# A change to a kernel

A Trainium2 kernel in raw Bass. Each change is traced through the code before it is run; then its result is given, and at the end why.

## The inputs

From the reference program:

~~~python
D_MODEL = 1024
BATCH = 1
SEQ = 256
DEPTH = 1
PLE_DIM = 256
MLA_HEADS = 8
QK_NOPE_DIM = 64
QK_ROPE_DIM = 32
V_HEAD_DIM = 64
Q_LORA_RANK = 384
KV_LORA_RANK = 256
ROPE_THETA = 10000.0
Q_BLOCK = 128
CONV_CHANNELS = 512
CONV_WIDTH = 31
MLA_WIDTH = MLA_HEADS * V_HEAD_DIM
D_MIX = MLA_WIDTH + CONV_CHANNELS
IN_PROJ_DIM = Q_LORA_RANK + KV_LORA_RANK + QK_ROPE_DIM + 2 * CONV_CHANNELS
D_FF = 2816
FFN_CONV_WIDTH = 3
NORM_EPS = 1e-6
DEPTH_2 = 2
CHUNK = 64
N_META = 16
DIFF_HEADS = 4
DIFF_HEAD_DIM = 64
DIFF_V_DIM = 2 * DIFF_HEAD_DIM
FOX_HEADS = 8
FOX_HEAD_DIM = 64
DIFF_QK_W = DIFF_HEADS * 2 * DIFF_HEAD_DIM
DIFF_V_W = DIFF_HEADS * DIFF_V_DIM
FOX_W = FOX_HEADS * FOX_HEAD_DIM
EVEN_IN_W = 2 * DIFF_QK_W + DIFF_V_W + 3 * FOX_W + FOX_HEADS
EVEN_MIX_W = DIFF_V_W + FOX_W
RET_HEADS = 4
RET_QK_DIM = D_MODEL // RET_HEADS
RET_V_DIM = 2 * RET_QK_DIM
RET_QK_W = RET_HEADS * RET_QK_DIM
RET_V_W = RET_HEADS * RET_V_DIM
RET_IN_W = 2 * RET_QK_W + 2 * RET_V_W
def setup_inputs(seed=0):
    out = dict(first_inputs(seed))
    for name, value in second_inputs(seed + 1).items():
        if name != "x":
            out[name + "_2"] = value
    return out
def setup_inputs(seed=0):
    import zlib
    import numpy as np
    out = dict(_drawn_inputs(seed))
    spreads = {}
    factors = {'g_q_a': 4.571,
     'g_kv_a': 3.035,
     'conv_b': 3.192,
     'conv_ln_b': 17.382,
     'ffn_dw_b': 8.0,
     'g_ple': 3.215,
     'diff_lambda_2': 5.55,
     'diff_subln_g_2': 35.53,
     'conv_ln_g': 2.726}
    for name, (base, spread) in spreads.items():
        noise = np.random.default_rng([zlib.crc32(name.encode()), seed]).standard_normal(out[name].shape)
        drawn = base * np.exp(spread * noise) if base else spread * noise
        out[name] = __import__('jax').numpy.asarray(drawn.astype(out[name].dtype))
    for name, factor in factors.items():
        out[name] = (out[name] * factor).astype(out[name].dtype)
    return out
~~~

## The kernel

This version passes the check below. Parts that the changes do not touch are left out, as marked.

~~~python
from contextlib import ExitStack
import numpy as np
import concourse.bass as bass
from concourse import mybir
F32 = mybir.dt.float32
F32R = mybir.dt.float32r
I32 = mybir.dt.int32
ALU = mybir.AluOpType
ACT = mybir.ActivationFunctionType
AX = mybir.AxisListType
P = 128
D = 1024
KD = D // P
N1 = 256
META = 16
N2 = N1 + META
HEADS, NOPE, ROPE, VDIM = 8, 64, 32, 64
# ... lines 18 to 24 left out
RH, RQK, RV = 4, 256, 512
CHUNK = 64
# ... lines 27 to 29 left out
SC1 = QHEAD ** -0.5
SC2 = 64 ** -0.5
NEG = -1.0e30
TOK = [(0, 80), (80, 128), (208, 64)]
# ... lines 34 to 40 stand in the diff
CHUNK_END = []
_p = _e = 0
for _name, _nc, _np in STAGES:
    C0[_name], P0[_name], E0[_name], PER[_name] = len(CHUNK_END), _p, _e, max(1, _nc // _np)
    _n = max(_nc, _np)
# ... lines 46 to 51 stand in the diff
def starts(rows):
    at, out = 0, {}
    for name, n in rows:
        out[name] = at
        at += n
    return out, at
R1AT, R1N = starts(ROWS1)
R2AT, R2N = starts(ROWS2)
UNITS = [(t, True, h, m) for t in (2, 1, 0) for h in range(4) for m in range(2)] + \
# ... lines 61 to 72 stand in the diff
    def up(self, by=1):
        self.n = self.n + by
        return self.n
def wait(eng, sem, value):
    if not isinstance(value, int) or value > 0:
        eng.wait_ge(sem, value)
def repeat(eng, turns, body):
    body(0)
    with eng.Fori(1, turns) as i:
        body(i)
def is_first(i):
    return isinstance(i, int) and i == 0
def at(i, n=1):
    return bass.ds(i, n)
def build(nc, a, out):
    with ExitStack() as ctx:
# ... lines 89 to 100 left out
        e_mem = sb("e_mem", [P, KD * N1])
        e = e_mem[:, :].rearrange("p (k n) -> p k n", k=KD)
        rw = e_mem[:, 0:4 * N2].rearrange("p (k n) -> p k n", k=4)
        sq = sb("sq", [P, 2, N2])
# ... lines 105 to 111 left out
        ta = sb("ta", [P, 2, N2])
        tb = sb("tb", [P, 2, N2])
        b_col = sb("b_col", [P, 4])
        ra = sb("ra", [P, 4, N2])
        fa = sb("fa", [P, 4, N2])
        ident = sb("ident", [P, P])
# ... lines 118 to 131 left out
        class Arena:
            def __init__(self):
                self.at = arena0
            def __call__(self, name, shape, dt=F32):
                size = 4 * int(np.prod(shape[1:]))
                t = nc.alloc_sbuf_tensor_at(name, shape, dt, offset=self.at)
                self.at += 32 * ((size + 31) // 32)
                return t
        m1 = Arena()
# ... lines 141 to 168 left out
        f1 = Arena()
        fh = f1("fh", [P, FT2, N2], F32R)
        fl = f1("fl", [P, FT2, N2], F32R)
        xr_at = f1.at
        xrh = f1("xrh", [P, KD, N2 + 2], F32R)
        xrl = f1("xrl", [P, KD, N2 + 2], F32R)
        gt = nc.alloc_sbuf_tensor_at("gt", [P, 2, 2 + N1], F32, offset=xr_at)
        e1 = Arena()
        qs = e1("qs", [P, 16, N2], F32R)
        ks = e1("ks", [P, 16, N2], F32R)
        ql = nc.alloc_sbuf_tensor_at("ql", [P, KD, N2], F32R, offset=y_at)
        ve = e1("ve", [P, 3, 1024])
        fg = e1("fg", [8, 4, N2])
        fgs = e1("fgs", [104, N2], F32R)
# ... lines 183 to 193 stand in the diff
        r2_at = r1.at
        rv = r1("rv", [P, 3, RH * RV])
        rs = r1("rs", [P, 2, 3, N2])
        rsq = r1("rsq", [P, 2, N2])
        r_rstd = r1("r_rstd", [P, N2])
        decay = r1("decay", [P, 4, 3, N2])
        r2 = Arena()
        r2.at = r2_at
# ... lines 202 to 208 stand in the diff
        ps = [ctx.enter_context(nc.psum_tensor(f"ps{b}", [P, 512], F32)) for b in range(8)]
        raw_landed = [sem("raw_landed0"), sem("raw_landed1")]
        w_hi_ready, w_lo_ready = sem("w_hi_ready"), sem("w_lo_ready")
        mm_done = sem("mm_done")
# ... lines 213 to 228 left out
        u_s_done, u_max, u_exp, u_alone, u_pn, u_t_done, u_pT, u_pv, u_ohi, u_o = (sem(n) for n in ("u_s_done", "u_max", "u_exp", "u_alone", "u_pn", "u_t_done", "u_pT", "u_pv", "u_ohi", "u_o"))
        gv_scaled, t0_ready, t1_ready, taps_ready, ge_ready, f_mul, f_hi, f_ready = (sem(n) for n in ("gv_scaled", "t0_ready", "t1_ready", "taps_ready", "ge_ready", "f_mul", "f_hi", "f_ready"))
        sig_ready = sem("sig_ready")
        qk_hi, q_twice, qk_ready, ve_ready, fb_done, fz_ready, fl_ready = (sem(n) for n in ("qk_hi", "q_twice", "qk_ready", "ve_ready", "fb_done", "fz_ready", "fl_ready"))
        sel_ready, cum_ready, cum_hi, cum_lo = (sem(n) for n in ("sel_ready", "cum_ready", "cum_hi", "cum_lo"))
        lam_sum, lam_exp, lam_one, lam_done, lam_ready = (sem(n) for n in ("lam_sum", "lam_exp", "lam_one", "lam_done", "lam_ready"))
        oasq_ready, oastat, oarstd, oan, oa_hi, oa_lo, gain_ready, u_inv = (sem(n) for n in ("oasq_ready", "oastat", "oarstd", "oan", "oa_hi", "oa_lo", "gain_ready", "u_inv"))
        relu_ready = sem("relu_ready")
        rqk_ready, rv_ready, rs_done, rs_ready, ro_done, ro_ready, rsq_ready, rstat, r_rstd_ready, ron_ready = (sem(n) for n in ("rqk_ready", "rv_ready", "rs_done", "rs_ready", "ro_done", "ro_ready", "rsq_ready", "rstat", "r_rstd_ready", "ron_ready"))
# ... lines 238 to 243 left out
        def f32(ap):
            return ap.bitcast(F32)
# ... lines 246 to 248 left out
        X_A, X_QKV, X_FFN, X_PLE, X_B, X_LN0, X_LN1, X_RET, X_LN2 = 0, 8, 13, 21, 29, 37, 45, 53, 61
        ALL, LAST = slice(0, N2), slice(META, N2)
# ... lines 251 to 255 left out
        def _(sp):
# ... lines 257 to 268 left out
            def columns(c, slot, w, kt, col, n=256):
                half = (kt + 1) // 2
                d, s = view(slot, kt, n), rows(w, kt)[:, :, at(col, n)]
                load(c, slot, (d[:, 0:half], s[:, 0:half]), (d[:, half:kt], s[:, half:kt]))
            def loop(name, count, w, kt):
                c = C0[name]
                def turn(i):
                    for u in range(2):
                        columns(c + 2 * i + u, (c + u) % 2, w, kt, 256 * (2 * i + u))
                repeat(sp, count // 2, turn)
            def deep(name, w, depth):
# ... lines 280 to 282 left out
                def turn(i):
                    for u in range(2):
                        for j, kt in enumerate(kts):
                            k = n * u + j
                            columns(c + 2 * n * i + k, (c + k) % 2, w[8 * j * P:(8 * j + kt) * P, :], kt, 256 * (2 * i + u))
# ... lines 288 to 315 left out
            columns(C0["ple"], C0["ple"] % 2, a["w_ple_proj"][0], 2, 0, D)
            def gate_up(i):
                for u in range(2):
                    c = C0["gate_up"] + u
                    d, col = view(c % 2, KD, 256), at(P * (2 * i + u), P)
                    load(c + 2 * i, c % 2, (d[:, :, 0:P], rows(a["w_ffn_gate"][0], KD)[:, :, col]),
                         (d[:, :, P:2 * P], rows(a["w_ffn_up"][0], KD)[:, :, col]))
            repeat(sp, FT // 2, gate_up)
# ... lines 324 to 334 stand in the diff
            deep("ffn_down0", a["ffn_w2_2"][0], FT2)
            rw = a["ret_w_in_2"][0]
            loop("ret_qk", 8, rw[:, 0:2048], KD)
            loop("ret_v", 8, rw[:, 2048:4096], KD)
            loop("ret_g", 8, rw[:, 4096:6144], KD)
# ... lines 340 to 342 left out
            for n in range(4):
                half, t = n // 2, n % 2
# ... lines 345 to 349 left out
        def _(pool):
# ... lines 351 to 360 left out
            def sums(n, values=None, cols=slice(0, N1)):
                for k in range(KD):
                    pool.wait_ge(sq_ready, KD * n + k + 1)
                    if k == 0:
                        wait(pool, stat_ready, n)
# ... lines 366 to 438 left out
                def turn(i):
                    for u in range(4):
                        m = 4 * i + u
                        pool.wait_ge(relu_ready, base - FT + m + 1)
                        pool.wait_ge(f_ready, base + m - 3)
                        nc.gpsimd.tensor_tensor(fa[:, u, cols], ra[:, u, cols], ra[:, u, cols], ALU.mult).then_inc(f_mul, 1)
                        if u % 2 == 1 and not (is_first(i) and u == 1):
                            for back in (3, 2):
                                low(m - back, (u - back) % 4)
# ... lines 448 to 465 left out
        def _(act):
# ... lines 467 to 476 left out
            def split_at(c):
                if c < CHUNKS:
                    split_hi(c % 2, c // 2, CHUNK_END[c - 2] if c >= 2 else 0)
            def split_in(name, i, per, k):
                c = C0[name] + 2 + k
                split_hi(c % 2, c // 2 + per // 2 * i, CHUNK_END[c - 2] + per * i)
# ... lines 483 to 658 left out
            for k in range(KD):
                act.wait_ge(h_ready, k + 1)
                A(xh[:, k, 0:N1], h[:, k, META:], ACT.Copy).then_inc(xh_ready, 1)
            nc.scalar.preload_act_table(ACT.Sigmoid)
            for j in range(4):
                p = P0["ple_gate"] + j
                act.wait_ge(mm_done, E0["ple_gate"] + j + 1)
                for m in range(2):
                    k = 2 * j + m
                    wait(act, h_ready, KD + k - 3 if k >= 4 else 0)
                    ins = A(ra[:, k % 4, 0:N1], ps[2 * (p % 2) + m][:, 0:N1], ACT.Sigmoid)
                    ins.then_inc(sig_ready, 1)
                split_at(C0["ple_gate"] + j + 2)
                for m in range(2):
# ... lines 673 to 690 stand in the diff
            link(A(fg[:, 2, :], fg[:, 1, :], ACT.Exp, scale=-1.0))
            A(fg[:, 3, :], fg[:, 2, :], ACT.Ln, bias=eps[0:8, 2:3]).then_inc(fl_ready, 1)
            act.wait_ge(cum_ready, 1)
            act.wait_ge(sel_ready, 3)
            for r0 in (0, 64):
# ... lines 696 to 703 stand in the diff
                    act.wait_ge(u_max, i + 1)
                    if i >= P2:
                        if i - P2 in ORDER:
                            act.wait_ge(u_t_done, ORDER[i - P2] + 1)
                        else:
                            act.wait_ge(u_pn, ORDER[i - P2 + 1] + 1)
                    A(p2[0:n, i % P2, 0:w], s2[0:n, i % 2, 0:w], ACT.Exp, bias=small[0:n, i, 1:2], scale=-1.0,
                      accum_out=small[0:n, i, 2:3]).then_inc(u_exp, 1)
                if i >= T_LAG and i - T_LAG in ORDER:
                    t, diff, hd, m = UNITS[i - T_LAG]
                    o = ORDER[i - T_LAG]
                    nq = TOK[t][1]
                    act.wait_ge(u_t_done, o + 1)
# ... lines 717 to 723 stand in the diff
                    o = ORDER[i - V_LAG]
# ... lines 725 to 731 stand in the diff
                        A(xh[:, 4 + hd // 2, q0:q0 + nq], ps[2 + g % 2][:, 0:nq], ACT.Copy).then_inc(u_ohi, 1)
            def diff_norm(n):
                if n in (0, 2, 4, 6):
                    hd = n // 2
                    act.wait_ge(u_ohi, 12)
                    A(oasq[:, hd, :], oa[:, hd, :], ACT.Square).then_inc(oasq_ready, 1)
                if n - 2 in (0, 2, 4, 6):
                    hd = (n - 2) // 2
                    act.wait_ge(oastat, hd + 1)
                    wait(act, oarstd, hd)
                    link(A(lnv[:, :], ps[1][:, 0:N2], ACT.Ln, bias=eps[:, 0:1], scale=1.0 / P))
                    A(oasq[:, hd, :], lnv[:, :], ACT.Exp, scale=-0.5).then_inc(oarstd, 1)
                if n - 5 in (0, 2, 4, 6):
# ... lines 745 to 766 stand in the diff
                            act.wait_ge(tile_ready, TILES[n] + k + 1)
                            A(xrh[:, k, cols], y[:, k, cols], ACT.Copy, scale=c1("ln_g_2", KD * j + k)).then_inc(xh_ready, 1)
                    for k in (2 * i, 2 * i + 1):
                        squares(n, k, y[:, k, cols], cols)
                    split_at(C0[name] + per * i + per - 1 + 2)
            def ffn_up(name, base, j, cols):
                def turn(i):
                    for u in range(2):
                        split_in(name, i, 2, u)
                        if u == 0 and is_first(i):
                            layer_stats(S_LN + j, j, cols)
                        for m in range(2):
                            t = 4 * i + 2 * u + m
                            act.wait_ge(raw_ready, base - FT + (16 if j else 0) + t + 1)
                            A(ra[:, 2 * u + m, cols], rw[:, 2 * u + m, cols], ACT.Relu, bias=b_col[:, 2 * u + m:2 * u + m + 1]).then_inc(relu_ready, 1)
                        if not (is_first(i) and u == 0):
                            for m in range(2):
                                high(4 * i + 2 * u + m - 2, 2 - 2 * u + m)
                    layer_apply(j, i, cols)
                def high(t, slot):
                    act.wait_ge(f_mul, base + t + 1)
                    A(fh[:, at(t), cols], fa[:, slot, cols], ACT.Copy).then_inc(f_hi, 1)
# ... lines 789 to 794 left out
            for c in range(8):
# ... lines 796 to 799 left out
                for m in range(2):
                    slot = 2 * (c % 2) + m
# ... lines 802 to 841 left out
        def _(dve):
# ... lines 843 to 852 left out
            def split_at(c):
                if c < CHUNKS:
                    split_lo(c, c % 2)
            def split_in(name, i, per, k):
                c = C0[name] + 2 + k
                split_lo(c + per * i, c % 2)
# ... lines 859 to 1048 left out
            def gate_up(i):
# ... lines 1050 to 1084 left out
            def residual(n, name, per, j, x0, cols):
                def columns(i):
                    if i > 0:
                        return
                    if j < 3:
                        dve.wait_ge(gb_hi, j + 1)
                        for c, gain in enumerate(("ln_g_2", "ln_b_2")):
                            r0 = R1AT[gain] + KD * j
                            V.tensor_tensor(xrl[:, :, N2 + c], col1[:, r0:r0 + KD], f32(xrh[:, :, N2 + c]), ALU.subtract)
                    if j > 0:
                        dve.wait_ge(hn_ready, KD * j)
                def put(k, bank):
                    V.scalar_tensor_tensor(y[:, k, cols], h[:, k, cols], ALPHA, bank[:, 0:size(cols)], ALU.mult, ALU.add).then_inc(tile_ready, 1)
# ... lines 1098 to 1103 left out
            for j in range(4):
                for k in (2 * j, 2 * j + 1):
                    dve.wait_ge(sig_ready, k + 1)
                    V.tensor_tensor(ta[:, k % 2, 0:N1], ra[:, k % 4, 0:N1], e[:, k, :], ALU.mult).then_inc(post_ready, 1)
                    dve.wait_ge(post_ready, 2 * KD + k + 1)
                    V.tensor_tensor(h[:, k, META:], h[:, k, META:], ta[:, k % 2, 0:N1], ALU.add).then_inc(h_ready, 1)
# ... lines 1110 to 1142 stand in the diff
            link(V.scalar_tensor_tensor(fg[:, 1, :], fg[:, 0, :], 0.0, fg[:, 3, :], ALU.min, ALU.subtract))
            link(V.tensor_tensor_scan(fg[:, 2, :], ones_row[:, :], fg[:, 1, :], 0.0, ALU.mult, ALU.add))
            V.tensor_scalar(fg[:, 0, :], fg[:, 2, :], -1.0 / SC2, None, ALU.mult).then_inc(cum_ready, 1)
            dve.wait_ge(cum_hi, 2)
            for r0 in (0, 64):
                V.tensor_tensor(fgs[r0 + 32:r0 + 40, :], fg[:, 0, :], f32(fgs[0:8, :]), ALU.subtract).then_inc(cum_lo, 1)
# ... lines 1149 to 1163 stand in the diff
                    t, diff, hd, m = UNITS[u]
                    n, w = TOK[t][1], SEEN[t]
                    pu, inv = p2[0:n, u % P2, 0:w], small[0:n, u, 3:4]
                    dve.wait_ge(u_exp, u + 1)
                    link(V.reciprocal(inv, small[0:n, u, 2:3]))
                    if diff and m == 1:
                        link(V.tensor_tensor(inv, inv, neg_lam[0:n, :], ALU.mult))
                        dve.wait_ge(u_alone, ORDER[u] + 1)
                        V.scalar_tensor_tensor(pu, pu, inv, p2[0:n, (u - 1) % P2, 0:w], ALU.mult, ALU.add).then_inc(u_pn, 1)
                    else:
                        V.tensor_scalar(pu, pu, inv, None, ALU.mult).then_inc(u_alone if diff else u_pn, 1)
                if i >= V_LAG + LOW_LAG:
                    t, diff, hd, m = UNITS[i - V_LAG - LOW_LAG]
                    if not diff and hd % 2 == 1:
                        g = 12 + (ORDER[i - V_LAG - LOW_LAG] - 12) // 2
                        q0, nq = TOK[t]
                        dve.wait_ge(u_ohi, g + 1)
                        V.tensor_tensor(xl[:, 4 + hd // 2, q0:q0 + nq], ps[2 + g % 2][:, 0:nq], f32(xh[:, 4 + hd // 2, q0:q0 + nq]),
                                        ALU.subtract).then_inc(u_o, 1)
            sub_gain = small[:, 63, 0:1]
            V.tensor_scalar(sub_gain, c2("diff_subln_g_2", 0), 1.0 - LAM_INIT, None, ALU.mult).then_inc(gain_ready, 1)
            def diff_norm(n):
                if n - 3 in (0, 2, 4, 6):
                    hd = (n - 3) // 2
                    dve.wait_ge(gain_ready, 1)
                    dve.wait_ge(oarstd, hd + 1)
                    V.scalar_tensor_tensor(oa[:, hd, :], oa[:, hd, :], sub_gain, oasq[:, hd, :], ALU.mult, ALU.mult).then_inc(oan, 1)
                if n - 6 in (0, 2, 4, 6):
# ... lines 1192 to 1201 stand in the diff
                V.scalar_tensor_tensor(var[:, cols], ps[4][:, 0:size(cols)], 1.0 / D, musq[:, cols], ALU.mult, ALU.subtract).then_inc(var_ready, 1)
                dve.wait_ge(rstd_ready, n + 1)
            def layer_apply(n, j, k, cols):
                V.tensor_tensor(y[:, at(k), cols], y[:, at(k), cols], mu[:, cols], ALU.add).then_inc(sub_ready, 1)
                dve.wait_ge(sub_ready, KD * j + k + 1)
                V.tensor_tensor(y[:, at(k), cols], y[:, at(k), cols], rstd[:, n % 3, cols], ALU.mult).then_inc(norm_ready, 1)
            def raw_tiles(event, bank, slot, n, done, used, cols):
                w = size(cols)
                dve.wait_ge(mm_done, event)
                wait(dve, raw_ready, done)
                for m in range(2):
                    V.scalar_tensor_tensor(ta[:, m, cols], mu[:, cols], ps[bank + m][:, w:w + 1], ps[bank + m][:, 0:w], ALU.mult, ALU.add).then_inc(raw_sub, 1)
                wait(dve, *used)
# ... lines 1215 to 1217 left out
                for m in range(2):
                    dve.wait_ge(raw_sub, done + m + 1)
                    V.tensor_tensor(rw[:, slot + m, cols], ta[:, m, cols], rstd[:, n % 3, cols], ALU.mult).then_inc(raw_ready, 1)
            def ffn_up(name, base, j, cols):
                raw0 = base + (16 if j else 0)
                def turn(i):
                    for u in range(2):
                        if u == 0 and is_first(i):
                            layer_var(S_LN + j, j, cols)
                        t = 4 * i + 2 * u
                        raw_tiles(E0[name] + 2 * i + u + 1, 2 * ((P0[name] + u) % 2), 2 * u, S_LN + j, raw0 + t, (relu_ready, base + t - 2), cols)
                        split_in(name, i, 2, u)
                    layer_apply(S_LN + j, j, i, cols)
# ... lines 1231 to 1235 left out
            for c in range(8):
                if c == 0:
                    layer_var(S_LN + 1, 1, ALL)
                raw_tiles(E0["ret_qk"] + c + 1, 2 * ((P0["ret_qk"] + c) % 2), 2 * (c % 2), S_LN + 1, FT2 + 2 * c, (rqk_ready, 2 * c - 2),
                          LAST if c < 4 else ALL)
                split_at(C0["ret_qk"] + c + 2)
                for k in RET_TILES[c]:
# ... lines 1243 to 1249 stand in the diff
                    hd, st = u // 3, u % 3
                    t0, sn = TOK[st]
                    dve.wait_ge(rs_done, u + 1)
# ... lines 1253 to 1264 left out
            def ret_gate(i):
                for u in range(2):
                    for m in range(2):
# ... lines 1268 to 1271 left out
                        V.tensor_tensor(fa[:, 2 * u + m, LAST], ra[:, 2 * u + m, LAST], o_tiles[:, at(t), LAST], ALU.mult).then_inc(y_mul, 1)
# ... lines 1273 to 1280 left out
            for n in range(4):
                half, t = n // 2, n % 2
# ... lines 1283 to 1285 left out
        def _(pe):
            T = nc.tensor
            rows_x, rows_q, rows_r, rows_f, rows_g = (xh, xl), (qxh, qxl), (xrh, xrl), (fh, fl), (gh, gl)
            def three(dst, w, x, first, last):
                T.matmul(dst, w[0], x[0], start=first, stop=False)
                T.matmul(dst, w[0], x[1], start=False, stop=False)
                return T.matmul(dst, w[1], x[0], start=False, stop=last)
            def tile(slot, at0, n):
                return whi[:, slot, at0:at0 + n], wlo[:, slot, at0:at0 + n]
            def product(c, slot, outs, x, at_x, cols, kt=KD, k0=0, first=True, last=True, ready=None, order=None):
                order = order or range(kt)
                halves = 0
                for n, k in enumerate(order):
                    half = 1 if (k + 1) * cols <= CH // 2 else 2
# ... lines 1300 to 1311 left out
            def x_from(base):
                return lambda k: pe.wait_ge(x_ready, base + k + 1)
            def f_from(base):
                return lambda k: pe.wait_ge(f_ready, base + k + 1)
            def outputs(name, turns, at_x, x, ready, free, per_pair, behind=None, first=0):
                def turn(i):
                    for u in range(2):
                        j = first + 2 * i + u
                        wait(pe, free, per_pair(j - 2))
                        start = u == 0 and is_first(i)
                        product(C0[name] + j, (C0[name] + u) % 2, pair(name, u, size(at_x)), x, at_x, 256,
                                ready=ready if start else None).then_inc(mm_done, 1)
                        if start and behind is not None:
                            behind()
                repeat(pe, turns, turn)
# ... lines 1327 to 1456 left out
            T.matmul(ps[6][:, 0:1], ones[0:1, :], lam_s[:, 4:5], start=True, stop=True).then_inc(lam_done, 1)
            outputs("mix_out", 2, TOK1, rows_x, mixed, tile_ready, lambda j: TILES[S_MIX] + 2 * j + 2 if not isinstance(j, int) or j >= 0 else 0)
            pe.wait_ge(p_ready, 1)
            pe.wait_ge(w_lo_ready, 2 * (C0["ple"] + 1))
            for j in range(4):
# ... lines 1462 to 1466 left out
                ins.then_inc(mm_done, 1)
# ... lines 1468 to 1473 left out
            for j in range(4):
                pe.wait_ge(tile_ready, TILES[S_FFN] + 2 * j - 2)
                for q, kt in enumerate(kts):
                    c = C0["down"] + 3 * j + q
                    product(c, c % 2, pair("down", j, N1), rows_f, TOK1, 256, kt=kt, k0=8 * q, first=q == 0, last=q == 2,
                            ready=f_from(0) if j == 0 else None).then_inc(mm_done, 1)
                if j == 1:
# ... lines 1481 to 1511 stand in the diff
                    ins = T.matmul(s, ql[r, unit // 2, q0:q0 + n], ks[r, unit, 0:w], start=False, stop=diff)
                    if not diff:
                        pe.wait_ge(cum_lo, 2)
# ... lines 1515 to 1556 stand in the diff
            def even_mix(k):
                pe.wait_ge(oa_lo, k + 1) if k < 4 else pe.wait_ge(u_o, 12)
            for j in range(4):
                wait(pe, tile_ready, TILES[S_LN] + 2 * (j - 1) if j >= 2 else 0)
                product(C0["even_out"] + j, (C0["even_out"] + j) % 2, pair("even_out", j, N2), rows_x, ALL, 256,
                        ready=even_mix if j == 0 else None).then_inc(mm_done, 1)
            def raw(cols):
                return slice(cols.start, N2 + 2)
            def mlp(j, layer, x0, raw0, hidden0, cols):
                outputs(f"ffn_up{layer}", FT2 // 4, raw(cols), rows_r, x_from(x0), raw_out,
                        lambda t: raw0 + t + 1 if not isinstance(t, int) or t >= 0 else 0, behind=lambda: stat(S_LN + j, cols))
                pe.wait_ge(raw_out, raw0 + FT2 // 2)
                outputs_deep(f"ffn_down{layer}", S_LN + j + 1, cols, rows_f, FT2, f_from(hidden0))
            mlp(0, 0, X_LN0, 0, FT, ALL)
            raw_from = lambda j: FT2 // 2 + j + 1
            outputs("ret_qk", 2, raw(LAST), rows_r, x_from(X_LN1), raw_out, raw_from, behind=lambda: stat(S_LN + 1, ALL))
# ... lines 1573 to 1579 stand in the diff
                for st in range(3):
                    u = 3 * hd + st
                    t0, sn = TOK[st]
                    wait(pe, rs_ready, u - 1)
                    tq = max(t0, META)
                    for kt in range(2):
                        ins = T.matmul(ps[4 + u % 2][0:sn, tq:N2], rqk[:, hd, 2 + kt, t0:t0 + sn], rqk[:, hd, kt, tq:N2], start=kt == 0, stop=kt == 1)
                    ins.then_inc(rs_done, 1)
            def ret_stat(n):
                hd = n // 4
                pe.wait_ge(rsq_ready, n + 1)
                wait(pe, r_rstd_ready, hd - 1)
                T.matmul(ps[hd % 2][:, 0:N1], ones[:, :], rsq[:, n % 2, LAST], start=n % 4 == 0, stop=n % 4 == 3).then_inc(rstat, 1)
            ret_scores(0)
            for hd in range(RH):
# ... lines 1595 to 1597 left out
                for q in range(4):
                    n = 4 * hd + q
                    wait(pe, ro_ready, n - 1)
# ... lines 1601 to 1624 left out
def constants():
    c = {"c_ident": np.eye(P)}
    rot = np.zeros((QHEAD, QHEAD))
    half = ROPE // 2
# ... lines 1629 to 1632 left out
    row, col = np.arange(P)[:, None], np.arange(P)[None, :]
    c["c_mask1"] = np.concatenate([np.zeros((P, P)), np.where(col <= row, 0.0, NEG)], axis=1)
    pos = np.arange(N2)
    chunk = (pos + CHUNK - META) // CHUNK
    mask2, alibi, decay = np.zeros((P, 3, N2)), np.zeros((P, 4, 3, N2)), np.zeros((P, 4, 3, N2))
    for t, (q0, n) in enumerate(TOK):
# ... lines 1639 to 1641 left out
        for hd in range(4):
# ... lines 1643 to 1660 left out
~~~

## The check

Each version is built for the chip and then run in the instruction-level simulator with its race detector on. The run must end, and the outputs must be finite and agree with the reference within bounds. A version can fail by a data race, a semaphore race, a deadlock, NaN or inf, wrong values, a read of memory that it has not written, or a refusal by the build. The simulator fills memory that was never written with NaN and refuses most reads of bytes that still belong to an earlier tile.

## Change 1, to the kernel above

~~~diff
--- before.py
+++ after.py
@@ -34,7 +34,8 @@
 SEEN = [80, 208, 272]
 CH = 2048
 STAGES = [("qkv_in", 3, 3), ("conv_in", 4, 4), ("q", 2, 4), ("kv", 1, 5), ("mix_out", 4, 4), ("ple", 1, 4),
-          ("gate_up", 22, 22), ("down", 12, 4), ("ple_gate", 4, 4), ("even_qk", 8, 8), ("even_v", 4, 4),
+          ("gate_up", 22, 22), ("down", 12, 4), ("ple_gate", 4, 4), ("even_dqk", 4, 4), ("even_v0", 2, 2),
+          ("even_fqk", 4, 4), ("even_v1", 2, 2),
           ("even_out", 4, 4), ("ffn_up0", 16, 16), ("ffn_down0", 16, 4), ("ret_qk", 8, 8), ("ret_v", 8, 8),
           ("ret_g", 8, 8), ("ret_out", 8, 4), ("ffn_up1", 16, 16), ("ffn_down1", 16, 4)]
 C0, P0, E0, PER = {}, {}, {}, {}
@@ -46,6 +47,7 @@
     CHUNK_END += [_e + (_n * (j + 1)) // _nc if _name != "kv" else _e + _n for j in range(_nc)]
     _p, _e = _p + _np, _e + _n
 CHUNKS = len(CHUNK_END)
+assert P0["even_dqk"] % 2 == P0["even_v0"] % 2 == P0["even_fqk"] % 2 == 0
 ROWS1 = [("g_mix_post", 8), ("g_ffn_pre", 8), ("g_ffn_post", 8), ("g_ple", 8), ("ln_g_2", 32), ("ln_b_2", 32)]
 ROWS2 = [("ffn_dw_w", 66), ("ffn_dw_b", 22), ("conv_b", 4), ("conv_ln_g", 4), ("conv_ln_b", 4), ("g_q_a", 3), ("g_kv_a", 2),
          ("diff_subln_g_2", 1)]
@@ -61,12 +63,13 @@
         [(t, False, h, 0) for t in (2, 1, 0) for h in range(8)]
 OUTS = [i for i, (t, d, h, m) in enumerate(UNITS) if not d or m == 1]
 ORDER = {i: n for n, i in enumerate(OUTS)}
-SBANK = (4, 5, 0)
-T_LAG, V_LAG = 3, 5
-LOW_LAG, AHEAD = 1, 1
-EARLY = 2
-NORM = 24 + V_LAG
+T_LAG, V_LAG = 4, 6
+LOW_LAG = 1
+DIFF = 24
+NORM = DIFF + V_LAG
 P2, PT2 = 4, 3
+def score_bank(i):
+    return 4 + i % 2 if i < DIFF else (4, 5, 0)[i % 3]
 class Count:
     def __init__(self, n=0):
         self.n = n
@@ -183,11 +186,9 @@
         sel = e1("sel", [104, 8], F32R)
         alibi = e1("alibi", [P, 4, 3, N2])
         mask2 = e1("mask2", [P, 3, N2])
-        e2 = Arena()
-        e2.at = xr_at
-        s2, p2 = ta, ra
-        oa = e2("oa", [P, 4, N2])
-        pt2 = e2("pt2", [P, PT2, 3, P])
+        s2, p2, oa = ta, ra, rw
+        pt2 = [mem.rearrange("p (k n) -> p k n", k=3) for mem in
+               (e_mem[:, 4 * N2:4 * N2 + 3 * P], e_mem[:, 4 * N2 + 3 * P:4 * N2 + 6 * P], sq[:, :, :].rearrange("p k n -> p (k n)")[:, 0:3 * P])]
         oasq = fa
         r1 = Arena()
         rqk = r1("rqk", [P, RH, 4, N2])
@@ -202,7 +203,7 @@
         gh = r2("gh", [P, 16, N2], F32R)
         gl = r2("gl", [P, 16, N2], F32R)
         otok = nc.alloc_sbuf_tensor_at("otok", [P, 2, D], F32, offset=arena0)
-        for area in (m1, f1, e2):
+        for area in (m1, f1):
             assert area.at <= nc.sbuf_usable_end, (area.at, nc.sbuf_usable_end)
         for area in (e1, r1, r2):
             assert area.at <= xr_at, (area.at, xr_at)
@@ -324,11 +325,8 @@
             deep("down", a["w_ffn_down"][0], FT)
             loop("ple_gate", 4, a["w_ple_gate"][0], KD)
             ew = a["even_w_in_2"][0]
-            for j, col in enumerate([0, 256, 512, 768, 1536, 1792, 2048, 2304]):
-                c = C0["even_qk"] + j
-                columns(c, c % 2, ew, KD, col)
-            for j, col in enumerate([1024, 1280, 2560, 2816]):
-                c = C0["even_v"] + j
+            for j, col in enumerate([0, 256, 512, 768, 1024, 1280, 1536, 1792, 2048, 2304, 2560, 2816]):
+                c = C0["even_dqk"] + j
                 columns(c, c % 2, ew, KD, col)
             loop("even_out", 4, a["even_w_out_2"][0], KD)
             loop("ffn_up0", 16, a["ffn_w1_2"][0], KD)
@@ -673,18 +671,17 @@
                     k = 2 * j + m
                     act.wait_ge(h_ready, KD + k + 1)
                     A(xrh[:, k, 0:N2], h[:, k, :], ACT.Copy).then_inc(xh_ready, 1)
-            def even_qk(i):
-                for c in range(4):
-                    act.wait_ge(mm_done, E0["even_qk"] + 4 * i + c + 1)
-                    for m in range(2):
-                        s0 = 8 * i + 2 * (2 * (c % 2) + m)
-                        bank = ps[2 * ((P0["even_qk"] + c) % 2) + m]
-                        for half in range(2):
-                            r = slice(64 * half, 64 * half + 64)
-                            ins = A((qs if c < 2 else ks)[r, at(s0 + half), :], bank[r, 0:N2], ACT.Copy)
-                        ins.then_inc(qk_hi, 1)
-                    split_in("even_qk", i, 4, c)
-            repeat(act, 2, even_qk)
+            def qk_high(c, turn, chunk):
+                act.wait_ge(mm_done, CHUNK_END[chunk])
+                for m in range(2):
+                    s0 = 8 * turn + 2 * (2 * (c % 2) + m)
+                    for half in range(2):
+                        r = slice(64 * half, 64 * half + 64)
+                        ins = A((qs if c % 4 < 2 else ks)[r, s0 + half, :], ps[2 * (c % 2) + m][r, 0:N2], ACT.Copy)
+                    ins.then_inc(qk_hi, 1)
+            for c in range(4):
+                qk_high(c, 0, C0["even_dqk"] + c)
+                split_at(C0["even_dqk"] + c + 2)
             nc.scalar.preload_act_table_set("natural_log_exp_and_others")
             act.wait_ge(fz_ready, 1)
             link(A(fg[:, 1, :], fg[:, 0, :], ACT.Abs))
@@ -696,8 +693,8 @@
                 A(fgs[r0:r0 + 8, :], fg[:, 0, :], ACT.Copy).then_inc(cum_hi, 1)
             def even_unit(i):
                 diff_norm(i - NORM)
-                if i == EARLY + 6:
-                    split_at(C0["even_v"] + 5)
+                if i == DIFF + 4:
+                    split_at(C0["even_out"] + 1)
                 if i < len(UNITS):
                     t, diff, hd, m = UNITS[i]
                     n, w = TOK[t][1], SEEN[t]
@@ -717,7 +714,7 @@
                     wait(act, u_pv, o + 1 - PT2)
                     for b in range(t + 1):
                         kn = TOK[b][1]
-                        ins = A(pt2[0:kn, o % PT2, b, 0:nq], ps[6 + o % 2][0:kn, P * b:P * b + nq], ACT.Copy)
+                        ins = A(pt2[o % PT2][0:kn, b, 0:nq], ps[6 + o % 2][0:kn, P * b:P * b + nq], ACT.Copy)
                     ins.then_inc(u_pT, 1)
                 if i >= V_LAG and i - V_LAG in ORDER:
                     t, diff, hd, m = UNITS[i - V_LAG]
@@ -725,7 +722,7 @@
                     q0, nq = TOK[t]
                     if diff:
                         act.wait_ge(u_pv, o + 1)
-                        A(oa[:, hd, q0:q0 + nq], ps[2 + o % 2][:, 0:nq], ACT.Copy).then_inc(u_ohi, 1)
+                        A(oa[:, hd, q0:q0 + nq], ps[6 + o % 2][:, 3 * P:3 * P + nq], ACT.Copy).then_inc(u_ohi, 1)
                     elif hd % 2 == 1:
                         g = 12 + (o - 12) // 2
                         act.wait_ge(u_pv, o + 1)
@@ -745,22 +742,20 @@
                     hd = (n - 5) // 2
                     act.wait_ge(oan, hd + 1)
                     A(xh[:, hd, :], oa[:, hd, :], ACT.Copy).then_inc(oa_hi, 1)
-            for i in range(EARLY):
-                even_unit(i)
-            def even_v(i):
-                for u in range(2):
-                    if u == 0 or is_first(i):
-                        split_in("even_v", i, 2, u)
-            repeat(act, 2, even_v)
-            for i in range(EARLY, len(UNITS) + V_LAG):
+            for c in range(8):
+                for i in range(3 * c, 3 * c + 3):
+                    even_unit(i)
+                if 2 <= c < 6:
+                    qk_high(c + 2, 1, C0["even_v0"] + c)
+                if c < 7:
+                    split_at(C0["even_v0"] + c + 2)
+            for i in range(DIFF, len(UNITS) + V_LAG):
                 even_unit(i)
             def residual(n, name, per, j, cols):
                 for i in range(4):
                     for q in range(per - 1):
                         split_at(C0[name] + per * i + q + 2)
                     if i == 0 and j < 3:
-                        if j == 0:
-                            act.wait_ge(oa_lo, 4)
                         raw_columns(j)
                     if j < 3:
                         for k in (2 * i, 2 * i + 1):
@@ -1110,33 +1105,26 @@
                 split_at(C0["ple_gate"] + j + 2)
                 for k in (2 * j, 2 * j + 1):
                     x_low(X_B, k, h[:, k, :], dst=(xrh, xrl))
-            def even_qk(i):
-                for c in range(4):
-                    for m in range(2):
-                        n = 2 * (c % 2) + m
-                        s0 = 8 * i + 2 * n
-                        bank = ps[2 * ((P0["even_qk"] + c) % 2) + m]
-                        dve.wait_ge(qk_hi, 8 * i + 2 * c + m + 1)
-                        for half in range(2):
-                            r, other = (slice(64 * k, 64 * k + 64) for k in (half, 1 - half))
-                            if c < 2:
-                                ins = V.tensor_tensor(ql[r, at(4 * i + n), :], bank[r, 0:N2], f32(qs[r, at(s0 + half), :]), ALU.subtract)
-                            else:
-                                ins = V.tensor_tensor(ks[other, at(s0 + half), :], bank[r, 0:N2], f32(ks[r, at(s0 + half), :]), ALU.subtract)
-                        ins.then_inc(qk_ready, 1)
-                    split_in("even_qk", i, 4, c)
-            def values(name, dst, ready):
-                def turn(i):
-                    for u in range(2):
-                        b = 2 * ((P0[name] + u) % 2)
-                        dve.wait_ge(mm_done, E0[name] + 2 * i + u + 1)
-                        for t, (r0, bank, c) in enumerate([(0, b, 0), (0, b, 256), (64, b + 1, 0)]):
-                            n = TOK[t][1]
-                            V.tensor_copy(dst[0:n, t, at(256 * (2 * i + u), 256)], ps[bank][r0:r0 + n, c:c + 256]).then_inc(ready, 1)
-                        if name != "even_v" or u == 0 or is_first(i):
-                            split_in(name, i, 2, u)
-                return turn
-            repeat(dve, 2, even_qk)
+            def qk_low(c, turn):
+                for m in range(2):
+                    n = 2 * (c % 2) + m
+                    s0 = 8 * turn + 2 * n
+                    bank = ps[2 * (c % 2) + m]
+                    dve.wait_ge(qk_hi, 8 * turn + 2 * (c % 4) + m + 1)
+                    for half in range(2):
+                        r, other = (slice(64 * k, 64 * k + 64) for k in (half, 1 - half))
+                        if c % 4 < 2:
+                            ins = V.tensor_tensor(ql[r, 4 * turn + n, :], bank[r, 0:N2], f32(qs[r, s0 + half, :]), ALU.subtract)
+                        else:
+                            ins = V.tensor_tensor(ks[other, s0 + half, :], bank[r, 0:N2], f32(ks[r, s0 + half, :]), ALU.subtract)
+                    ins.then_inc(qk_ready, 1)
+            def value_tiles(dst, b, j, ready):
+                for t, (r0, bank, c) in enumerate([(0, b, 0), (0, b, 256), (64, b + 1, 0)]):
+                    n = TOK[t][1]
+                    V.tensor_copy(dst[0:n, t, at(256 * j, 256)], ps[bank][r0:r0 + n, c:c + 256]).then_inc(ready, 1)
+            for c in range(4):
+                qk_low(c, 0)
+                split_at(C0["even_dqk"] + c + 2)
             dve.wait_ge(fb_done, 1)
             V.tensor_scalar(fg[:, 0, :], ps[7][0:8, 0:N2], f_bias[:, 0:1], None, ALU.add).then_inc(fz_ready, 1)
             dve.wait_ge(fl_ready, 1)
@@ -1149,15 +1137,15 @@
             dve.wait_ge(table_in, 32)
             def even_unit(i):
                 diff_norm(i - NORM)
-                if i == EARLY + 6:
-                    split_at(C0["even_v"] + 5)
+                if i == DIFF + 4:
+                    split_at(C0["even_out"] + 1)
                 if i < len(UNITS):
                     t, diff, hd, m = UNITS[i]
                     n, w = TOK[t][1], SEEN[t]
                     dve.wait_ge(u_s_done, i + 1)
                     wait(dve, u_exp, i - 1)
                     mask = alibi[0:n, hd, t, 0:w] if diff else mask2[0:n, t, 0:w]
-                    V.tensor_tensor_reduce(s2[0:n, i % 2, 0:w], ps[SBANK[i % 3]][0:n, 0:w], mask, -SC2, 3.0e38,
+                    V.tensor_tensor_reduce(s2[0:n, i % 2, 0:w], ps[score_bank(i)][0:n, 0:w], mask, -SC2, 3.0e38,
                                            ALU.add, ALU.min, small[0:n, i, 1:2]).then_inc(u_max, 1)
                 if 1 <= i <= len(UNITS):
                     u = i - 1
@@ -1192,10 +1180,17 @@
                     hd = (n - 6) // 2
                     dve.wait_ge(oa_hi, hd + 1)
                     V.tensor_tensor(xl[:, hd, :], oa[:, hd, :], f32(xh[:, hd, :]), ALU.subtract).then_inc(oa_lo, 1)
-            for i in range(EARLY):
-                even_unit(i)
-            repeat(dve, 2, values("even_v", ve, ve_ready))
-            for i in range(EARLY, len(UNITS) + V_LAG + LOW_LAG):
+            for c in range(8):
+                for i in range(3 * c, 3 * c + 3):
+                    even_unit(i)
+                if 2 <= c < 6:
+                    qk_low(c + 2, 1)
+                else:
+                    dve.wait_ge(mm_done, CHUNK_END[C0["even_v0"] + c])
+                    value_tiles(ve, 2 * (c % 2), c if c < 2 else c - 4, ve_ready)
+                if c < 7:
+                    split_at(C0["even_v0"] + c + 2)
+            for i in range(DIFF, len(UNITS) + V_LAG + LOW_LAG):
                 even_unit(i)
             def layer_var(n, j, cols):
                 dve.wait_ge(mu_ready, j + 1)
@@ -1243,7 +1238,12 @@
                     layer_apply(S_LN + 1, 1, k, ALL)
                 for k in RET_TILES[c - 1] if c else ():
                     x_low(X_RET, k, h[:, k, :], cols=ALL)
-            repeat(dve, 4, values("ret_v", rv, rv_ready))
+            def ret_values(i):
+                for u in range(2):
+                    dve.wait_ge(mm_done, E0["ret_v"] + 2 * i + u + 1)
+                    value_tiles(rv, 2 * ((P0["ret_v"] + u) % 2), 2 * i + u, rv_ready)
+                    split_in("ret_v", i, 2, u)
+            repeat(dve, 4, ret_values)
             dve.wait_ge(decay_in, 16)
             for u in range(3 * RH + 6):
                 if u < 3 * RH:
@@ -1481,31 +1481,27 @@
                     stat(S_E)
             stat(S_FFN)
             outputs("ple_gate", 2, TOK1, rows_x, x_from(X_PLE), sig_ready, lambda j: 2 * j + 2)
-            outputs("even_qk", 4, ALL, rows_r, x_from(X_B), qk_ready, lambda j: 2 * j + 2)
-            def values(name, turns, x, free):
-                def turn(i):
-                    for u in range(2):
-                        j = 2 * i + u
-                        slot, b = (C0[name] + u) % 2, 2 * ((P0[name] + u) % 2)
-                        wait(pe, free, 3 * (j - 1))
-                        pe.wait_ge(w_lo_ready, 2 * (C0[name] + j + 1))
-                        for q0, bank, c in ((0, b, 0), (TOK[1][0], b, 256), (N2 - P, b + 1, 0)):
-                            for k in range(KD):
-                                ins = three(ps[bank][:, c:c + 256], [v[:, k, q0:q0 + P] for v in x], tile(slot, 256 * k, 256), k == 0, k == KD - 1)
-                        ins.then_inc(mm_done, 1)
-                repeat(pe, turns, turn)
+            outputs("even_dqk", 2, ALL, rows_r, x_from(X_B), qk_ready, lambda j: 2 * j + 2)
+            def value_products(slot, b, x):
+                for q0, bank, c in ((0, b, 0), (TOK[1][0], b, 256), (N2 - P, b + 1, 0)):
+                    for k in range(KD):
+                        ins = three(ps[bank][:, c:c + 256], [v[:, k, q0:q0 + P] for v in x], tile(slot, 256 * k, 256), k == 0, k == KD - 1)
+                    yield ins
             pe.wait_ge(gates_in, 32)
             for k in range(KD):
                 ins = T.matmul(ps[7][0:8, 0:N2], wf[:, k, :], h[:, k, :], start=k == 0, stop=k == KD - 1)
             ins.then_inc(fb_done, 1)
             def even_unit(i):
-                if i == EARLY + 1:
+                if i == DIFF:
+                    pe.wait_ge(qk_ready, 16)
+                    pe.wait_ge(q_twice, 16)
+                if i == DIFF + 2:
                     pe.wait_ge(ve_ready, 12)
                 if i < len(UNITS):
                     t, diff, hd, m = UNITS[i]
                     (q0, n), w = TOK[t], SEEN[t]
-                    wait(pe, u_max, i - 2)
-                    s = ps[SBANK[i % 3]][0:n, 0:w]
+                    wait(pe, u_max, i - 1 if i < DIFF + 2 else i - 2)
+                    s = ps[score_bank(i)][0:n, 0:w]
                     unit = 2 * hd + m if diff else 8 + hd
                     r = slice(64 * (unit % 2), 64 * (unit % 2) + 64)
                     T.matmul(s, qs[:, unit, q0:q0 + n], ks[:, unit, 0:w], start=True, stop=False)
@@ -1515,42 +1511,59 @@
                         rows = slice(r.start, r.start + 40)
                         ins = T.matmul(s, sel[rows, hd:hd + 1].broadcast_to([40, n]), fgs[rows, 0:w], start=False, stop=True)
                     ins.then_inc(u_s_done, 1)
-                if i >= T_LAG + AHEAD and i - T_LAG - AHEAD in ORDER:
-                    t, o = UNITS[i - T_LAG - AHEAD][0], ORDER[i - T_LAG - AHEAD]
+                if i >= T_LAG and i - T_LAG in ORDER:
+                    t, o = UNITS[i - T_LAG][0], ORDER[i - T_LAG]
                     nq = TOK[t][1]
                     pe.wait_ge(u_pn, o + 1)
-                    wait(pe, u_pT, o - 1)
+                    wait(pe, u_ohi if o < 14 else u_pT, o - 1)
                     for b in range(t + 1):
                         k0, kn = TOK[b]
-                        ins = T.transpose(ps[6 + o % 2][0:kn, P * b:P * b + nq], p2[0:nq, (i - T_LAG - AHEAD) % P2, k0:k0 + kn], ident[0:nq, 0:nq])
+                        ins = T.transpose(ps[6 + o % 2][0:kn, P * b:P * b + nq], p2[0:nq, (i - T_LAG) % P2, k0:k0 + kn], ident[0:nq, 0:nq])
                     ins.then_inc(u_t_done, 1)
-                if i >= V_LAG + AHEAD and i - V_LAG - AHEAD in ORDER:
-                    t, diff, hd, m = UNITS[i - V_LAG - AHEAD]
-                    o, nq = ORDER[i - V_LAG - AHEAD], TOK[UNITS[i - V_LAG - AHEAD][0]][1]
+                if i >= V_LAG and i - V_LAG in ORDER:
+                    t, diff, hd, m = UNITS[i - V_LAG]
+                    o, nq = ORDER[i - V_LAG], TOK[UNITS[i - V_LAG][0]][1]
                     pe.wait_ge(u_pT, o + 1)
                     if diff:
-                        g, r, v0, vn = o, slice(0, P), P * hd, P
-                        wait(pe, u_ohi, g - 1)
+                        dst, v0, vn = ps[6 + o % 2][:, 3 * P:3 * P + nq], P * hd, P
+                        if o == 0:
+                            pe.wait_ge(ve_ready, 6)
                     else:
-                        g, r, v0, vn = 12 + (o - 12) // 2, slice(64 * (hd % 2), 64 * (hd % 2) + 64), 512 + 64 * hd, 64
-                        pe.wait_ge(u_ohi, g - 1) if g < 14 else pe.wait_ge(u_o, g - 13)
+                        g, v0, vn = 12 + (o - 12) // 2, 512 + 64 * hd, 64
+                        dst = ps[2 + g % 2][64 * (hd % 2):64 * (hd % 2) + 64, 0:nq]
+                        wait(pe, u_o, g - 13)
                     for b in range(t + 1):
                         kn = TOK[b][1]
-                        ins = T.matmul(ps[2 + g % 2][r, 0:nq], ve[0:kn, b, v0:v0 + vn], pt2[0:kn, o % PT2, b, 0:nq], start=b == 0, stop=b == t)
+                        ins = T.matmul(dst, ve[0:kn, b, v0:v0 + vn], pt2[o % PT2][0:kn, b, 0:nq], start=b == 0, stop=b == t)
                     ins.then_inc(u_pv, 1)
-                n = i - NORM - AHEAD - 1
+                n = i - NORM - 1
                 if n in (0, 2, 4, 6):
                     pe.wait_ge(oasq_ready, n // 2 + 1)
                     wait(pe, oarstd, n // 2)
                     T.matmul(ps[1][:, 0:N2], ones[:, :], oasq[:, n // 2, :], start=True, stop=True).then_inc(oastat, 1)
-            pe.wait_ge(qk_ready, 16)
-            pe.wait_ge(q_twice, 16)
-            for i in range(EARLY):
-                even_unit(i)
-            values("even_v", 2, rows_r, ve_ready)
-            pe.wait_ge(ve_ready, 9)
+            freed = [(qk_ready, 6), (qk_ready, 8), (ve_ready, 3), (ve_ready, 6), (qk_ready, 10), (qk_ready, 12), (qk_ready, 14), (qk_ready, 16)]
             pe.wait_ge(fz_ready, 1)
-            for i in range(EARLY, len(UNITS) + V_LAG + AHEAD):
+            pe.wait_ge(q_twice, 8)
+            pe.wait_ge(qk_ready, 8)
+            for c in range(8):
+                chunk = C0["even_v0"] + c
+                pe.wait_ge(*freed[c])
+                if 2 <= c < 6:
+                    for k in range(KD):
+                        pe.wait_ge(w_lo_ready, 2 * chunk + 1 + k // 4)
+                        for m in range(2):
+                            ins = three(ps[2 * (c % 2) + m][:, 0:N2], tile(chunk % 2, 256 * k + P * m, P), [v[:, k, ALL] for v in rows_r], k == 0, k == KD - 1)
+                        if k == KD - 1:
+                            ins.then_inc(mm_done, 1)
+                        if k in (2, 5, 7):
+                            even_unit(3 * c + (2, 5, 7).index(k))
+                else:
+                    pe.wait_ge(w_lo_ready, 2 * (chunk + 1))
+                    for t, ins in enumerate(value_products(chunk % 2, 2 * (c % 2), rows_r)):
+                        if t == 2:
+                            ins.then_inc(mm_done, 1)
+                        even_unit(3 * c + t)
+            for i in range(DIFF, len(UNITS) + V_LAG):
                 even_unit(i)
             pe.wait_ge(u_max, len(UNITS))
             pe.wait_ge(oarstd, 4)
@@ -1573,7 +1586,14 @@
             outputs("ret_qk", 2, raw(ALL), rows_r, None, raw_out, raw_from, first=4)
             pe.wait_ge(raw_out, FT2 // 2 + 8)
             pe.wait_ge(x_ready, X_RET + KD)
-            values("ret_v", 4, rows_x, rv_ready)
+            def ret_values(i):
+                for u in range(2):
+                    wait(pe, rv_ready, 3 * (2 * i + u - 1))
+                    pe.wait_ge(w_lo_ready, 2 * (C0["ret_v"] + 2 * i + u + 1))
+                    for ins in value_products((C0["ret_v"] + u) % 2, 2 * ((P0["ret_v"] + u) % 2), rows_x):
+                        pass
+                    ins.then_inc(mm_done, 1)
+            repeat(pe, 4, ret_values)
             pe.wait_ge(rv_ready, 24)
             pe.wait_ge(rqk_ready, 16)
             def ret_scores(hd):
~~~

### Trace

1. Hunks in order.
- STAGES: `even_qk`/`even_v` become `even_dqk` 4, `even_v0` 2, `even_fqk` 4, `even_v1` 2. A parity assert is added.
- Constants: `T_LAG, V_LAG = 4, 6`, `DIFF = 24`, and `score_bank` uses banks 4/5 for diff units and 4/5/0 later.
- Memory: `oa` becomes `rw` (in `e_mem`); `pt2` becomes three views in `e_mem` and `sq`; arena `e2` goes.
- SP: weight columns are streamed in the new order.
- ACT: `qk_high` is unrolled; `even_unit` uses the new `pt2`, and the diff result is read from `ps[6 + o % 2]` columns 384 on; the loop interleaves 8 chunks with 24 units; `act.wait_ge(oa_lo, 4)` goes.
- DVE: `qk_low`, `value_tiles`, the same interleave, `ret_values`.
- PE: `value_products` as a generator, changed waits in `even_unit`, the interleave, `ret_values`.

2. Views. `e_mem` holds 8*256 = 2048 floats per partition. `rw` takes 0..1088, `pt2[0]` 1088..1472, `pt2[1]` 1472..1856. `sq` is 2*272 = 544 floats and `pt2[2]` takes 384 of them. All fit and are disjoint. The old content `e` is last read by DVE in `ta = ra * e`, before `h_ready`. ACT waits `act.wait_ge(h_ready, KD + k + 1)` for its copy to `xrh`, before any write of `pt2` or `oa`. This closes for `e_mem`. The readers of `sq` are in Pool lines left out.

3. Does removing `act.wait_ge(oa_lo, 4)` expose a race? It kept `raw_columns` off an `oa` that lay over `xrh`. `oa` now lies in `rw`, so `xrh` columns 272, 273 no longer overlap it. The PE value products read only columns below 272. Closed for that pair.

4. Banks 0 to 3 and `freed`. Chunk c uses banks 2*(c%2) and the next one.
- c=0 waits `qk_ready` 6: dqk chunk 2 (banks 0, 1) is fully read by then.
- c=1 waits 8.
- c=2 and c=3 wait `ve_ready` 3 and 6, the value copies of chunks 0 and 1.
- c=4 and c=5 wait `qk_ready` 10 and 12, from chunks 2 and 3.
- c=6 and c=7 wait 14 and 16.

Each count matches the last reader of the pair. Fox scores in bank 0 start after `pe.wait_ge(qk_ready, 16)` at i=24. The last value chunk is c=7, banks 2 and 3. Bank 0's value read of c=6 must finish before a fox score uses bank 0 at i=26: `if i == DIFF + 2: pe.wait_ge(ve_ready, 12)` covers that.

5. Does the interleave stall in its first and middle trips? PE in chunk 0 emits units 0, 1, 2 after its three value groups. Unit 2 waits `u_max` 1, which DVE gives at its unit 0. DVE then runs units 0 to 2 and waits `mm_done` of chunk 0, posted before PE's unit 2. In chunk 2, i=7 carries the first product: o=0, unit 1, 1+6=7, which waits `ve_ready` 6, from chunks 0 and 1. PE chunk 4 waits `qk_ready` 10, posted by DVE after its units 6 to 8, which PE emitted in chunk 2. No cycle there.

6. `p2` reuse. ACT unit i with i-4 in ORDER waits `u_t_done`, from PE's transposes in even_unit(i), whose `u_pn` comes from DVE's even_unit(i-3). PE's scores of unit i come first in the same call. No cycle there.

7. Shared banks 6/7 in the diff phase. Diff outputs are odd units, unit = 2o+1. Transposes of o run at i = 2o+1+4 = 2o+5, products at i = 2o+7. The product goes to columns 384..511 of the bank holding o's transposes, after `pe.wait_ge(u_pT, o + 1)`, so the transpose data has been read. The next user of the bank is the transposes of o+2, at i = 2o+9, with `wait(pe, u_ohi if o < 14 else u_pT, o - 1)`. For o=2 at i=9 this is `u_ohi` 1, met after product 0 at i=7. For o=11 at i=27 it is `u_ohi` 10, met after product 9 at i=25. Closed through o=11.

8. Does the same wait hold when fox units begin? Every fox unit is an output: unit 24 is o=12, unit 25 is o=13. The rate doubles while the lag stays 4.
- o=12: transposes at i=28, waiting `u_ohi` 11. That needs product o=10, unit 21, at i=27. Met.
- o=13: transposes at i = 25+4 = 29. Since 13 < 14 the wait is `u_ohi` ≥ 12. The twelfth increment comes from ACT copying product o=11, which is unit 23, and its product is emitted by PE at i = 23+6 = 29.

9. Which comes first inside PE's even_unit(29)? The printed order is scores, then the block `if i >= T_LAG and i - T_LAG in ORDER:`, then the block `if i >= V_LAG and i - V_LAG in ORDER:`. So the wait for `u_ohi` 12 stands in front of the only matmul that raises `u_pv` to 12. ACT's copy for o=11 has `act.wait_ge(u_pv, o + 1)`, that is 12.

Can another increment raise `u_ohi`? The only other `then_inc(u_ohi, 1)` printed is the fox one, `elif hd % 2 == 1`, first for unit 25 at ACT i=31, behind the stalled copy and needing `u_pv` 14. It cannot come sooner. PE's issue stream is program order; the Trainium skill lets only weight loads pass in-flight matmuls, and MATMULs stay in program order, so the later product cannot pass the wait.

10. Is `u_ohi` at most 11 at that point? Units 0 to 23 are 3 tiles by 4 heads by 2 maps, so 12 diff outputs, one increment each. Those with o=0..10 have been made; o=11 has not. PE stops for ever; ACT stops at `u_pv` 12; DVE stops on `u_s_done` for unit 30. The cycle PE → ACT → PE is complete.

11. Remaining places. `ret_values` on PE and DVE keeps the earlier counts 3*(j-1). `even_out` split at i=28 waits on chunk `even_v1`'s first matmuls, already issued. No other fault shows in the printed lines.

12. Weighing. The one fault is a wait placed before its own producer at i=29, certain on every schedule. Nothing printed before it shows a race; the hidden readers of `sq` are the only open point. The forecast is a deadlock in the diff-to-fox transition.

Verdict before the run: it deadlocks (chance of passing: 3 in 100).

### Result

The version deadlocked.

~~~text
DeadlockException: Deadlock detected!
simulate(): machine quiescent with 23 timeline(s) still parked — deadlock:
  Core 0: PE waits for ACT, ACT waits for PE.
  The program has branches, so an instruction said to be still to come may never run.
  Core 0: PE is stuck at I-9273 (Matmult, kernel.py:1521): u_ohi (Sem194) is 11 and must be >= 12. ACT I-2634 (Activation, kernel.py:725) would add 1, but comes 5 instructio
~~~

## Trying a fix

Steps 8 and 9 found it: at line 1521 PE needs `u_ohi` 12, stands at 11, and ACT's copy at line 725 would add it; the message is cut after that. Moving the product forward alone fails: ACT's unit 29 needs `u_t_done` 14 before that copy.

~~~diff
--- before.py
+++ after.py
@@ -1516,5 +1516,7 @@
                     nq = TOK[t][1]
                     pe.wait_ge(u_pn, o + 1)
-                    wait(pe, u_ohi if o < 14 else u_pT, o - 1)
+                    wait(pe, u_ohi if o < 13 else u_pT, o - 1)
+                    if o == 15:
+                        pe.wait_ge(u_ohi, 12)
                     for b in range(t + 1):
                         k0, kn = TOK[b]
@@ -1524,5 +1526,5 @@
                     t, diff, hd, m = UNITS[i - V_LAG]
                     o, nq = ORDER[i - V_LAG], TOK[UNITS[i - V_LAG][0]][1]
-                    pe.wait_ge(u_pT, o + 1)
+                    pe.wait_ge(u_pT, 14 if o == 11 else o + 1)
                     if diff:
                         dst, v0, vn = ps[6 + o % 2][:, 3 * P:3 * P + nq], P * hd, P
~~~

Transposes 13 now need only `u_pT` 12, given at ACT unit 27. Product 11 shares bank 7 with them, in columns from 384; waiting for `u_pT` 14 lets ACT finish reading first, and that copy needs only `u_pv` 11. Transposes 15 wait until ACT has read product 11. No new cycle appears. The remaining risk is a fault hidden in the fox phase or in the left-out readers of `sq`. Chance of passing: 83 in 100.

The patched version passed the check.

The run bears out the cycle; no chip ran the patched version. The three waits were not tried apart. In the forecast "need only `u_pT` 12" is false: `u_pn` 14 stays. So is "needs only `u_pv` 11": ACT's copy also waits `u_t_done` 14. The patch cures the order; its third wait keeps product 11 from overlapping ACT's copy of transposes 13. Bank 3, untested, could take that product instead, with ACT's read moved too; transposes 13 would still have to go without the wait for `u_ohi` 12.

## Why change 1 failed

The rule comes from the code: on one in-order queue a wait must not stand before the instruction that its only producer needs. The Trainium skill, on the page "TensorE: Matmul & The Clock Gate", has MATMULs stay in program order, so a chip would hang too (not run). The earlier kernel's transposes had only `u_pT` as their bank guard, beside `u_pn`, with products in banks 2 and 3.

The trace in hindsight. The forecast before the run was right, by the right cause; steps 8 and 9 decided it. Step 10 is false at "ACT stops at `u_pv` 12": in `even_unit(29)` ACT waits `u_t_done` for `ORDER[25] + 1` before its Exp, so it stops there. The cycle still closes. Step 6 is false at "No cycle there" for i=29: the transposes that this Exp needs stand behind a wait for a copy that follows the Exp on ACT. Step 11 is false at "chunk `even_v1`'s first matmuls": `split_at(C0["even_out"] + 1)` uses `CHUNK_END[c - 2]`, the end of the second and last `even_v1` chunk. The count `3*(j-1)` in step 11 is PE's alone; `ret_values` on DVE waits `mm_done`. Step 2 left the Pool readers of `sq` open; the patched version keeps those views and passes, so that doubt is settled for the simulator only.

To carry over. When a guard waits on a later stage's copy, work out which call emits what that copy needs, and what the instructions before the copy on its own queue need. None of these may stand behind the wait on the waiting queue. Recompute this wherever the order or the rate changes, as here from an output every second unit to one every unit.
